# A change to a kernel

A Trainium2 kernel in raw Bass. Each change is traced through the code before it is run; then its result is given, and at the end why.

## The inputs

From the reference program:

~~~python
D_MODEL = 1024
BATCH = 1
SEQ = 256
DEPTH = 2
CHUNK = 64
HG_HEADS = 4
HG_DK = 128
HG_W = HG_HEADS * HG_DK
RET_HEADS = 4
RET_DK = 128
RET_DV = 256
RET_QK = RET_HEADS * RET_DK
RET_V = RET_HEADS * RET_DV
ML_HEADS = 4
ML_DK = 128
ML_DV = 256
ML_QK = ML_HEADS * ML_DK
ML_V = ML_HEADS * ML_DV
CONV_W = 4
D_FF = 4 * D_MODEL
EPS = 1e-6
GATE_CAP = 15.0
ROPE_BASE = 10000.0
N_EVEN = (DEPTH + 1) // 2
N_ODD = DEPTH // 2
EVEN_IN = 4 * HG_W + 2 * RET_QK + 2 * RET_V
EVEN_OUT = HG_W + RET_V
ODD_IN = 2 * ML_QK + 2 * ML_V + 2 * ML_HEADS
DEPTH_2 = 1
N_HEADS_ATTN = 8
HEAD_DIM = 64
ATTN_WIDTH = N_HEADS_ATTN * HEAD_DIM
MOBA_BLOCK = 256
MOBA_TOPK = 3
Q_CHUNK = 32
ROPE_THETA = 500000.0
ROT_DIM = HEAD_DIM // 4
CONV_WIDTH = 512
CONV_K = 3
N_BRANCH = 2
IN_COLS = 3 * ATTN_WIDTH + 3 * CONV_WIDTH + N_BRANCH * D_MODEL
N_GROUPS = 4
EXPERTS_PER_GROUP = 8
N_EXPERTS = N_GROUPS * EXPERTS_PER_GROUP
TOPK_IN_GROUP = 2
D_EXPERT = 512
MOE_BLOCK = 128
N_MOD = 6
def setup_inputs(seed=0):
    out = dict(first_inputs(seed))
    for name, value in second_inputs(seed + 1).items():
        if name != "x":
            out[name + "_2"] = value
    return out
def setup_inputs(seed=0):
    import zlib
    import numpy as np
    out = dict(_drawn_inputs(seed))
    spreads = {}
    factors = {'hg_lower_bound': 2.865,
     'od_conv_b': 6.742,
     'b_ada_2': 5.265,
     'g_norm1_2': 8.0,
     'g_norm2_2': 35.877,
     'g_q_2': 64.0,
     'g_k_2': 64.0,
     'conv_b_2': 64.0,
     'b_rg_2': 64.0,
     'b_re_2': 64.0,
     'w_pa_2': 3.709}
    for name, (base, spread) in spreads.items():
        noise = np.random.default_rng([zlib.crc32(name.encode()), seed]).standard_normal(out[name].shape)
        drawn = base * np.exp(spread * noise) if base else spread * noise
        out[name] = __import__('jax').numpy.asarray(drawn.astype(out[name].dtype))
    for name, factor in factors.items():
        out[name] = (out[name] * factor).astype(out[name].dtype)
    return out
~~~

## The kernel

This version passes the check below. Parts that the changes do not touch are left out, as marked.

~~~python
from contextlib import ExitStack
import numpy as np
import concourse.bass as bass
from concourse import mybir
F32 = mybir.dt.float32
ALU = mybir.AluOpType
ACT = mybir.ActivationFunctionType
AX = mybir.AxisListType
P = 128
T = 256
TT = T // P
D = 1024
KT = D // P
# ... lines 14 to 25 left out
BW = 4096
# ... lines 27 to 31 left out
B_EV_IN = 0
B_EV_OUT = B_EV_IN + EV_IN
B_MLP0 = B_EV_OUT + EV_OUT
B_OD_IN = B_MLP0 + MLP_B
B_OD_OUT = B_OD_IN + OD_IN
B_MLP1 = B_OD_OUT + OD_OUT
B_IN2 = B_MLP1 + MLP_B
B_PA = B_IN2 + 8
B_PB = B_IN2 + 10
B_IN2_AT = [B_IN2 + b for b in (0, 1, 2, 3, 4, 5, 6, 7, 9, 11)]
B_WO = B_IN2 + IN2 + PA + PB
B_MOE = B_WO + WO
ADA = 6
C_ID = 0
C_TRI = C_ID + P
C_CAU = C_TRI + P
C_NEG = C_CAU + P
C_SEL = C_NEG + 3 * P
C_CS2 = C_SEL + 4 * P
C_FIRST = C_CS2 + 4 * 8
C_ONE = C_FIRST + 8
C_PLACE = C_ONE + P
C_STEP = C_PLACE + 64
C_KEEP = C_STEP + 8
M_LEV = 0
M_DEC = M_LEV + 8 * P
M_CS = M_DEC + 4 * 3 * P
M_END = M_CS + 4 * 64
R_G = 0
R_CW = 32
R_CB = 64
R_G1, R_G2 = 72, 80
R_CW2 = 88
R_CB2 = 100
R_C = 104
R_END = 112
PROJ_BLOCKS = ([B_EV_IN + b for b in range(EV_IN)] + [B_OD_IN + b for b in range(OD_IN)]
               + B_IN2_AT)
SEVEN = ([B_EV_IN + b for b in (1, 2, 3, 8, 9)] + [B_OD_IN + b for b in (1, 2, 3, 5)]
         + B_IN2_AT[1:])
SUM_BUFS = ((0, 2, 3), (3, 0, 2), (2, 3, 0))
MIX_EV = [(6, 0, 1536, 0), (7, 1, 1536, 0), (4, 0, 4096, 4), (5, 0, 4608, 8), (6, 1, 4096, 4), (7, 1, 4608, 8)]
MIX_OD = [(4, 0, 2048, 0), (6, 1, 2048, 0), (5, 0, 2560, 4), (7, 1, 2560, 4)]
Y_BLOCKS = [B_EV_OUT + EV_OUT - 1, B_OD_OUT + OD_OUT - 1]
NGRP = FF // NB
AR_END = 14592
CAP = 32
GRP = 4
QUADS = NE // GRP
QB = 3 * GRP
MOE_BLOCKS = QUADS * QB
MOE_SLOTS = (10, 6, 7, 3, 1, 9, 5, 4, 2, 0, 8)
# ... lines 84 to 94 stand in the diff
    i = np.arange(P)
    s, t = i[:, None], i[None, :]
    keep = np.zeros((P, C_KEEP), np.float32)
    keep[:, C_ID:C_ID + P] = s == t
    keep[:, C_TRI:C_TRI + P] = (s <= t) & (s // CH == t // CH)
    keep[:, C_CAU:C_CAU + P] = s <= t
    neg = np.where(t > s, -BIG, 0.0)
    keep[:, C_NEG:C_NEG + P] = neg
    keep[:, C_NEG + 2 * P:C_NEG + 3 * P] = neg
    for h in range(4):
        keep[h, C_SEL + h * P:C_SEL + (h + 1) * P] = 1.0
    pos = np.arange(T, dtype=np.float32)
    half = 8
    inv = (500000.0 ** (-np.arange(0, 2 * half, 2, dtype=np.float32) / np.float32(2 * half))).astype(np.float32)
    ang = (pos[:, None] * inv[None, :]).astype(np.float32)
    for tt in range(TT):
        keep[:, C_CS2 + tt * 8:C_CS2 + tt * 8 + 8] = np.cos(ang[tt * P:(tt + 1) * P])
        keep[:, C_CS2 + 16 + tt * 8:C_CS2 + 16 + tt * 8 + 8] = np.sin(ang[tt * P:(tt + 1) * P])
    keep[:, C_FIRST:C_FIRST + 8] = np.arange(8, 0, -1)
    keep[:, C_ONE:C_ONE + P] = 1.0
    keep[:, C_PLACE:C_PLACE + 64] = np.arange(1, 65)
    keep[:, C_STEP:C_STEP + T // CAP] = np.arange(T // CAP) * CAP + 0.5
    mix = np.zeros((P, M_END), np.float32)
    mix[:, M_LEV:M_LEV + P] = s == t
    for n in range(7):
        m = 1 << n
        mix[:, M_LEV + (n + 1) * P:M_LEV + (n + 2) * P] = (
            (s // (2 * m) == t // (2 * m)) & (s // m % 2 == 0) & (t // m % 2 == 1))
    for h in range(4):
        lg = np.log1p(-np.exp2(-5.0 - h))
        at = M_DEC + h * 3 * P
        diag = np.where(s <= t, np.exp(lg * (t - s)), 0.0)
        mix[:, at:at + P] = diag
        mix[:, at + P:at + 2 * P] = np.exp(lg * (t + P - s))
        mix[:, at + 2 * P:at + 3 * P] = diag
    inv = (10000.0 ** (-np.arange(64, dtype=np.float32) / np.float32(64))).astype(np.float32)
    ang = (pos[:, None] * inv[None, :]).astype(np.float32)
    for tt in range(TT):
        mix[:, M_CS + tt * 64:M_CS + tt * 64 + 64] = np.cos(ang[tt * P:(tt + 1) * P])
        mix[:, M_CS + 128 + tt * 64:M_CS + 128 + tt * 64 + 64] = np.sin(ang[tt * P:(tt + 1) * P])
    return keep, mix
def block_program(nc, A, out):
    ctx = ExitStack()
    with ctx:
        sems = {}
        def sem(name):
            if name not in sems:
                sems[name] = ctx.enter_context(nc.semaphore(name))
            return sems[name]
        def sb(name, *shape):
            return ctx.enter_context(nc.sbuf_tensor(name, list(shape), F32))
        def sb_i(name, *shape):
            return ctx.enter_context(nc.sbuf_tensor(name, list(shape), mybir.dt.int32))
        X = sb("x_rows", P, TT, D)
        XH = sb("normalised", P, TT * D + KT * T)
        XN = XH[:, 0:TT * D].rearrange("p (t n) -> p t n", t=TT)
        HT = XH[:, TT * D:TT * D + KT * T].rearrange("p (k t) -> p k t", k=KT)
        PR = sb("proj_rows", P, TT, 10 * NB)
        W = sb("weights", P, WSLOTS, BW)
        AR = sb("arena", P, AR_END)
        W10 = sb("early_weights", P, BW)
# ... lines 156 to 159 left out
        MC = sb("mod_cols", P, 4, KT)
        GM = sb("gain_cols", P, 2, KT)
# ... lines 162 to 164 left out
        WR = sb("router_weights", P, KT, NG + NE)
        WG = sb("gate_weights", P, KT, 8)
        G4 = sb("gate_bias", 4, 4)
        PS = ctx.enter_context(nc.psum_tensor("PS", [P, 8, NB], F32))
# ... lines 169 to 177 left out
        K1 = 1024
# ... lines 179 to 216 left out
        AW = PRF[:, 6 * K1:10 * K1].rearrange("p (k n) -> p k n", k=KT)
# ... lines 218 to 245 left out
        LT = PRF[0:NG + NE, 2 * BW + D + 640:2 * BW + D + 640 + T]
        XG = X[:, 0, :].rearrange("p (k t) -> p k t", k=KT)
# ... lines 248 to 250 left out
        SEL1 = GA[:, 0, NB + T:D].rearrange("p (t e c) -> p t e c", t=TT, e=GRP)
        SELW = HN[:, 512:768].rearrange("p (t e c) -> p t e c", t=TT, e=GRP)
        YSB = PRF[:, 2 * BW:2 * BW + D]
# ... lines 254 to 261 left out
        def moe_slot(j):
            s = moe_block_slot(j)
            if s < WSLOTS:
                return W[:, s, :]
            if s < WSLOTS + 2:
                return PRF[:, (s - WSLOTS) * BW:(s - WSLOTS + 1) * BW]
            if s == WSLOTS + 4:
                return XH[:, 0:BW]
            if s == WSLOTS + 6:
                return W10[:, :]
            if s == WSLOTS + 5:
                return AR[:, 2 * K1:2 * K1 + BW]
            at = AR_END - (WSLOTS + 4 - s) * BW
            return AR[:, at:at + BW]
# ... lines 276 to 280 left out
        def fulls(b):
            return 16 * (b // SLOTS + 1)
        def n_type(w, at):
            return w[:, bass.ds(at, NB)].rearrange("(k p) n -> p k n", p=P)
        def k_type(w, at):
            return w[bass.ds(at, NB), :].rearrange("(k p) n -> p k n", p=P)
        def wn(s):
            return W[:, s, :].rearrange("p (k n) -> p k n", k=KT)
        def wk(s):
            return W[:, s, :].rearrange("p (k n) -> p k n", k=4)
        ROW_LOADS = [(R_G + 8 * (2 * l + i), 0, A["norm_g"][l, 2 * i].rearrange("(k p) -> k p", p=P))
                     for l in range(2) for i in range(2)]
        ROW_LOADS += [
            (R_CW, 0, A["od_conv_w"][0].rearrange("j (k p) -> (j k) p", p=P)),
            (R_CB, 0, A["od_conv_b"].rearrange("a (k p) -> (a k) p", p=P)),
            (R_G1, 0, A["g_norm1_2"].rearrange("a (k p) -> (a k) p", p=P)),
            (R_G2, 0, A["g_norm2_2"].rearrange("a (k p) -> (a k) p", p=P)),
            (R_CW2, 0, A["conv_w_2"][0].rearrange("j (k p) -> (j k) p", p=P)),
            (R_CB2, 0, A["conv_b_2"].rearrange("a (k p) -> (a k) p", p=P)),
            (R_C, 0, A["c_2"].rearrange("a (k p) -> (a k) p", p=P)),
            (0, P, A["b_ada_2"].rearrange("a (k p) -> (a k) p", p=P)),
        ]
        def row_loads(queue, loads):
            for at, col, src in loads:
                queue.dma_start(ROWS[at:at + src.shape[0], col:col + P], src).then_inc(sem("rows_in"), 16)
        def small_loads(ld):
            ld("head_in", HN[:, 0:128], A["ev_hg_norm_g"][0].partition_broadcast(P))
            ld("head_in", HN[:, 128:384], A["ev_ret_norm_g"][0].partition_broadcast(P))
            ld("head_in", HN[:, 384:640], A["od_ml_norm_g"][0].partition_broadcast(P))
            ld("head_in", HN[:, 640:704], A["g_q_2"][0].partition_broadcast(P))
            ld("head_in", HN[:, 704:768], A["g_k_2"][0].partition_broadcast(P))
            ld("router_in", RB[:, 0:NG], A["b_rg_2"][0].partition_broadcast(P))
            ld("router_in", RB[:, NG:NG + NE], A["b_re_2"][0].partition_broadcast(P))
            ld("router_in", WR[:, :, 0:NG], A["w_rg_2"][0].rearrange("(k p) n -> p k n", p=P))
            ld("router_in", WR[:, :, NG:NG + NE], A["w_re_2"][0].rearrange("(k p) n -> p k n", p=P))
            ld("gate_in", WG[:, :, :], A["od_w_in"][0, :, 6 * NB:6 * NB + 8].rearrange("(k p) n -> p k n", p=P))
            for g in range(2):
                ld("gate_in", G4[:, g:g + 1], A["od_gate_b"][0, g].rearrange("(h a) -> h a", a=1))
        block = ctx.enter_context(nc.Block())
        @block.sync
        def _(sp):
            def load(b, src):
                s = slot_of(b)
                if b >= SLOTS:
                    sp.wait_ge(sem("block_used"), b - SLOTS + 1)
                sp.dma_start(W[:, s, :].rearrange("p (k n) -> p k n", n=src.shape[2]), src)\
                  .then_inc(sem(f"slot{s}_full"), 16)
            xv = A["x"][0].rearrange("(t p) n -> p t n", p=P)
            sp.dma_start(IDN, A["keep"][:, 0:P]).then_inc(sem("const_in"), 16)
            for tt in range(TT):
                sp.dma_start(X[:, tt, :], xv[:, tt, :]).then_inc(sem(f"x{tt}_in"), 16)
            def ld(name, dst, src):
                sp.dma_start(dst, src).then_inc(sem(name), 16)
# ... lines 334 to 344 stand in the diff
                if b == 0:
                    ld("lb_in", LB, A["hg_lower_bound"].partition_broadcast(P))
                elif b == 2:
                    row_loads(nc.sync, ROW_LOADS[1:])
                    ld("mix_in", MX, A["mix"])
                    ld("mix_in", CK[:, P:C_KEEP], A["keep"][:, P:C_KEEP])
                elif b == 3:
                    small_loads(ld)
            for b in range(EV_OUT):
                load(B_EV_OUT + b, k_type(A["ev_w_out"][0], b * NB))
            def mlp_loads(l, base):
                w1, w2 = A["mlp_w1"][l], A["mlp_w2"][l]
                for b in range(MLP_B):
                    if b < NGRP:
                        load(base + b, n_type(w1, b * NB))
                    else:
                        load(base + b, k_type(w2, (b - NGRP) * NB))
                    if l == 0 and b == 2:
                        ld("ga_in", GA[:, 0, :], A["b_ada_2"][0, 2 * D:3 * D].partition_broadcast(P))
                        ld("ga_in", GA[:, 1, :], A["b_ada_2"][0, 5 * D:6 * D].partition_broadcast(P))
                    if 3 <= b < 3 + ADA:
                        j = ADA * l + b - 3
                        sp.wait_ge(sem("ada_free"), j + 1)
                        sp.dma_start(AW, n_type(A["w_ada_2"][0], j * NB)).then_inc(sem("ada_full"), 16)
            mlp_loads(0, B_MLP0)
            for b in range(OD_IN):
                load(B_OD_IN + b, n_type(A["od_w_in"][0], b * NB))
            for b in range(OD_OUT):
                load(B_OD_OUT + b, k_type(A["od_w_out"][0], b * NB))
            mlp_loads(1, B_MLP1)
            expert_load(0)
            for b in range(8):
                load(B_IN2_AT[b], n_type(A["w_in_2"][0], b * NB))
            load(B_PA, k_type(A["w_pa_2"][0], 0))
            load(B_IN2_AT[8], n_type(A["w_in_2"][0], 8 * NB))
            load(B_PB, k_type(A["w_pb_2"][0], 0))
            load(B_IN2_AT[9], n_type(A["w_in_2"][0], 9 * NB))
            for b in range(WO):
                load(B_WO + b, k_type(A["w_o_2"][0], b * NB))
            def slot_free(j, before):
                sp.wait_ge(sem("block_used"), before + (B_MOE + (j - NSLOT) // GRP * GRP + GRP))
            def last_load(x, half):
                e, at = NE - GRP + x, slice(half * NB, (half + 1) * NB)
# ... lines 388 to 397 stand in the diff
                    last_load(x, 0)
                for x in range(GRP):
                    last_load(x, 1)
            sp.wait_ge(sem("block_used"), B_PB + 1)
            expert_load(1)
            expert_load(2)
            sp.wait_ge(sem("block_used"), B_IN2_AT[9] + 1)
            expert_load(3)
            expert_load(4)
            sp.wait_ge(sem("part_sum"), len(SEVEN))
            expert_load(5)
            sp.wait_ge(sem("merged"), 2)
            expert_load(6)
            sp.wait_ge(sem("mg_T"), 3)
            expert_load(7)
            for c in range(2):
                sp.wait_ge(sem("block_used"), B_WO + c + 1)
# ... lines 415 to 426 stand in the diff
                for tt in range(TT):
                    sp.wait_ge(sem(f"x_final{tt}"), half + 1)
                    sp.dma_start(out_v[:, tt, at], X[:, tt, at]).then_inc(sem("out_stored"), 16)
            sp.wait_ge(sem("out_stored"), 64)
        @block.gpsimd
        def _(pool):
            powers = [0]
            def power(a, b, n, name, count):
                powers[0] += 1
                pool.wait_ge(sem(name), count)
                nc.gpsimd.tensor_scalar(ST[:, a:b], ST[:, a:b], 1.0 / n, EPS, ALU.mult, ALU.add)\
                    .then_inc(sem("mean_ready"), 1)
                pool.wait_ge(sem("mean_ready"), powers[0])
                nc.gpsimd.tensor_tensor(ST[:, a:b], ST[:, a:b], ST[:, 192:192 + b - a], ALU.pow)\
                    .then_inc(sem("rstd_ready"), 1)
            def mean_power(at, other, name, count):
                powers[0] += 1
                pool.wait_ge(sem(name), count)
                more = EPS if other is None else ST[:, other:other + 1]
                nc.gpsimd.tensor_scalar(ST[:, at:at + 1], ST[:, at:at + 1], more, 0.0 if other is None else EPS,
                                        ALU.add, ALU.add).then_inc(sem("mean_ready"), 1)
                pool.wait_ge(sem("mean_ready"), powers[0])
                nc.gpsimd.tensor_tensor(ST[:, at:at + 1], ST[:, at:at + 1], ST[:, 192:193], ALU.pow)\
                    .then_inc(sem("rstd_ready"), 1)
            def norm_powers(n):
                mean_power(0, None, "x_sq", 3 * n + 1)
                mean_power(1, 4, "x_sq", 3 * n + 3)
            def y_powers(r):
                mean_power(2, None, "y_sq", 3 * r + 1)
                mean_power(3, 5, "y_sq", 3 * r + 3)
            def gains(r, name, count):
                pool.wait_ge(sem(name), count)
                nc.gpsimd.dma_start(GB, A["norm_g"][r // 2, 1 + 2 * (r % 2)].partition_broadcast(P))\
                    .then_inc(sem("gain_in"), 16)
            nc.gpsimd.memset(ST[:, 192:224], -0.5).then_inc(sem("half_ready"), 1)
            pool.wait_ge(sem("half_ready"), 1)
            norm_powers(0)
            pool.wait_ge(sem("hg_kT"), 2)
            pool.wait_ge(sem("mix_in"), 32)
            for n in range(8):
                pool.wait_ge(sem("hg_exp"), n + 1)
                if n >= 2:
                    pool.wait_ge(sem("hg_prod"), n)
                nc.gpsimd.tensor_tensor(KS[n % 2], KTT, EX[n % 2].rearrange("p (a b) -> p a b", a=4),
                                        ALU.mult).then_inc(sem("hg_ks"), 1)
            pool.wait_ge(sem("proj_taken"), 6)
            x = PR[:, :, 2048:3072].rearrange("p t (h x d) -> p t h x d", x=2, d=64)
            r = RR.rearrange("p t (h x d) -> p t h x d", x=2, d=64)
            t1 = PR[:, 1, 0:512].rearrange("p (h d) -> p h d", h=8)
            t2 = PR[:, 1, 512:1024].rearrange("p (h d) -> p h d", h=8)
            steps = [0]
            def rope_step(out_, in0, in1, op):
# ... lines 479 to 512 left out
        def _(pe):
# ... lines 514 to 535 left out
            def proj_block(b, norm=None):
                s, n = slot_of(b), proj_n[0]
                pe.wait_ge(sem(f"slot{s}_full"), fulls(b))
                if n >= 2:
                    pe.wait_ge(sem("proj_taken"), n - 1)
                for tt in range(TT):
# ... lines 542 to 546 left out
                    for k in range(KT):
                        last = mm(PS[:, 2 * (n % 2) + tt, :], HT[:, k, tt * P:(tt + 1) * P], wn(s)[:, k, :],
                                  start=(k == 0), stop=(k == KT - 1))
                last.then_inc(sem("block_used"), 1)
                proj_n[0] += 1
            def seven_block(b):
# ... lines 553 to 559 left out
                def product(at, lhs, rhs, first):
                    for k in range(4):
                        last = mm(at, lhs[:, k, :], rhs[:, k, :], start=(first and k == 0), stop=(k == 3),
                                  skip_group_check=not first)
                    return last
                pe.wait_ge(sem(f"slot{s}_full"), fulls(b))
# ... lines 566 to 591 left out
            def out_block(b, lhs, k0, first, last_k, bank=0, mark=True, tile1=()):
                s = slot_of(b)
                pe.wait_ge(sem(f"slot{s}_full"), fulls(b))
                def step(tt, kk, n):
                    return mm(PS[:, bank + 2 * tt + n, :], lhs[:, k0 + kk, tt * P:(tt + 1) * P],
                              wk(s)[:, kk, n * NB:(n + 1) * NB],
                              start=(first and kk == 0), stop=(last_k and kk == 3))
# ... lines 599 to 712 left out
            def values(col, n, dens=None, tile0=None):
                pe.wait_ge(sem("score_p"), 4 * n)
                for tt in range(TT):
                    for h in range(4):
                        v = slice(col + h * RV_D, col + (h + 1) * RV_D)
# ... lines 718 to 736 left out
            def mlp(l, base, norm):
                keep_warm(7, 5)
                transpose_stream(norm)
                for g in range(NGRP):
                    b, h = base + g, g % 2
                    s = slot_of(b)
                    pe.wait_ge(sem(f"slot{s}_full"), fulls(b))
                    if g >= 2:
                        pe.wait_ge(sem("hid_relu"), 2 * (NGRP * l + g - 1))
                    for j in range(4):
                        for k in range(KT):
                            if g == 0 and j == 0 and k % 4 == 0:
                                pe.wait_ge(sem("hT_ready"), 4 * norm + 3 + k // 4)
                            last = mm(PS[:, 4 + 2 * h + j // 2, (j % 2) * T:(j % 2 + 1) * T],
                                      wn(s)[:, k, j * P:(j + 1) * P], HT[:, k, :],
                                      start=(k == 0), stop=(k == KT - 1))
# ... lines 753 to 762 left out
                top, low = slice(0, P), slice(P, T)
                for g in range(NGRP):
                    b, e = base + NGRP + g, g % 2
                    w = wk(slot_of(b))
                    pe.wait_ge(sem(f"slot{slot_of(b)}_full"), fulls(b))
# ... lines 768 to 787 left out
            for g in range(2):
                for k in range(KT):
                    last = mm(PS[0:4, 7, g * T:(g + 1) * T], WG[:, k, 4 * g:4 * g + 4], HT[:, k, :],
                              start=(k == 0), stop=(k == KT - 1))
# ... lines 792 to 838 left out
            def logits(h):
                pr = slice(64 * (h % 2), 64 * (h % 2) + 64)
# ... lines 841 to 858 left out
            for tt in range(TT):
                for h in range(AH):
                    o = PS[:, 6 + tt, h * AD:(h + 1) * AD]
                    v = slice(1024 + h * AD, 1024 + (h + 1) * AD)
# ... lines 863 to 893 left out
            open_rows(0)
            keep_warm(7, 2)
            transpose_stream(5, 1)
            pe.wait_ge(sem("router_in"), 64)
            for tt in range(TT):
                for k in range(KT):
                    if k == 0:
                        pe.wait_ge(sem("hT_ready"), 16 + TT + tt + 1)
                    elif k == 4:
                        pe.wait_ge(sem("hT_high"), TT + tt + 1)
                    last = mm(PS[0:NG + NE, 4 + tt, 0:P], WR[:, k, :], HT[:, k, tt * P:(tt + 1) * P],
                              start=(k == 0), stop=(k == KT - 1))
                last.then_inc(sem("router_raw"), 1)
            quad(6, [HT[:, j, 0:P] for j in range(4)]).then_inc(sem("h2_raw"), 1)
            pe.wait_ge(sem("router_taken"), 2)
            for tt in range(TT):
                last = nc.tensor.transpose(PS[:, 4, tt * 64:tt * 64 + NG + NE], LT[:, tt * P:(tt + 1) * P],
                                           IDN[0:NG + NE, 0:NG + NE])
            last.then_inc(sem("router_raw"), 1)
            quad(7, [HT[:, 4 + j, 0:P] for j in range(4)]).then_inc(sem("h2_raw"), 1)
            for half in range(2):
                pe.wait_ge(sem("h2_rows"), half + 1)
                quad(6 + half, [HT[:, 4 * half + j, P:T] for j in range(4)]).then_inc(sem("h2_raw"), 1)
            pe.wait_ge(sem("x_new"), 15)
            open_rows(1)
            pe.wait_ge(sem("router_taken"), TT + 1)
            keep_warm(5, 1)
            pe.wait_ge(sem("chosen"), 1)
            mm(PS[:, 4, 0:NE], CK[:, C_CAU:C_CAU + P], SEL[:, 0, :], start=True, stop=True)
            mm(PS[:, 4, NE:2 * NE], ONE, SEL[:, 0, :], start=True, stop=False)
            mm(PS[:, 4, NE:2 * NE], CK[:, C_CAU:C_CAU + P], SEL[:, 1, :], start=False, stop=True)
            mm(PS[:, 4, 64:64 + NE], ONE, SEL[:, 0, :], start=True, stop=False)
            mm(PS[:, 4, 64:64 + NE], ONE, SEL[:, 1, :], start=False, stop=True).then_inc(sem("places_raw"), 1)
            pe.wait_ge(sem("h2_rows"), 4)
            def gather():
                for dt in range(KT):
                    for tt in range(TT):
                        last = mm(PS[:, 6 + dt // 4, (dt % 4) * P:(dt % 4 + 1) * P], H2R[:, tt, dt * P:(dt + 1) * P],
                                  SEL1[:, tt, :, :], start=(tt == 0), stop=(tt == TT - 1))
                    if dt % 4 == 3:
                        last.then_inc(sem("ex_gather"), 1)
            def scatter(half, last_quad=False):
                for tt in range(TT):
                    last = mm(PS[:, 2 * tt + half, :], SWT[:, tt * P:(tt + 1) * P], YSB[:, half * NB:(half + 1) * NB],
                              start=False, stop=last_quad, skip_group_check=True)
                    if last_quad:
                        last.then_inc(sem(f"moe_half{half}"), 1)
            def quad_of_experts(q, r):
                n = r * QUADS + q
                last_quad = q == QUADS - 1
                def arrived(kind):
                    for x in range(GRP):
# ... lines 946 to 963 stand in the diff
                    pe.wait_ge(sem("ex_y1"), n)
                    for half in range(2):
                        scatter(half)
                pe.wait_ge(sem("ex_hid"), n + 1)
                for j in range(4):
                    last = nc.tensor.transpose(PS[:, 4, j * P:(j + 1) * P], HIDR[:, j * P:(j + 1) * P], IDN)
                last.then_inc(sem("ex_T"), 1)
                pe.wait_ge(sem("ex_weights"), n + 1)
                for tt in range(TT):
                    last = nc.tensor.transpose(PS[:, 5, tt * P:(tt + 1) * P],
                                               SELW[:, tt, :, :].rearrange("p e c -> p (e c)"), IDN)
                last.then_inc(sem("ex_swT_raw"), 1)
                if not last_quad:
                    pe.wait_ge(sem("ex_places"), n + 2)
                    gather()
                pe.wait_ge(sem("ex_hT"), n + 1)
                if not last_quad:
                    arrived(2)
                for half in range(2):
                    if last_quad:
                        if half:
                            pe.wait_ge(sem("ex_swT"), n + 1)
                            pe.wait_ge(sem("ex_y0"), n + 1)
                            scatter(0, True)
                            keep_warm(4, 1)
                        pe.wait_ge(sem(f"last{half}_full"), r * (16 * GRP) + 16 * GRP)
                    else:
                        pe.wait_ge(sem(("ex_xg0", "ex_xg1")[half]), n + 2)
                    for kk in range(4):
                        for x in range(GRP):
                            w = moe_slot(q * QB + 2 * GRP + x).rearrange("p (k n) -> p k n", k=4)
                            last = mm(PS[CAP * x:CAP * (x + 1), 6 + half, :], HIDT[:, kk, CAP * x:CAP * (x + 1)],
                                      w[:, kk, half * NB:(half + 1) * NB], start=(kk == 0), stop=(kk == 3),
                                      tile_position=(0, CAP * x))
                    if half == 0:
                        last.then_inc(sem("ex_y_raw"), 1)
                last.then_inc(sem("block_used"), GRP)
            def expert_round(r):
                pe.wait_ge(sem("ex_places"), r * QUADS + 1)
                gather()
                for q in range(QUADS):
                    quad_of_experts(q, r)
                pe.wait_ge(sem("ex_y1"), r * QUADS + QUADS)
                scatter(1, True)
            expert_round(0)
            n_rounds = rounds(pe)
            with pe.If(n_rounds > 1):
                with pe.Fori(1, n_rounds) as r:
                    expert_round(r)
        @block.scalar
        def _(act):
            a = nc.scalar.activation
# ... lines 1016 to 1021 left out
            def evac(cols, func, scale=1.0):
                n = n_proj[0]
                act.wait_ge(sem("block_used"), PROJ_BLOCKS[n] + 1)
                src = PS[:, 2 * (n % 2):2 * (n % 2) + 2, :]
                a(PR[:, :, cols:cols + NB], src, func, scale=scale).then_inc(sem("proj_taken"), 1)
                n_proj[0] += 1
                act.wait_ge(sem("proj_taken"), n + 1)
            def part(b, i):
# ... lines 1030 to 1032 left out
                src = PS[:, bank + 1, T:NB] if i == 1 else PS[:, bank, 0:T]
                act.wait_ge(sem("proj_part"), 5 * m + i + 1)
                a(part_rows(b)[:, at:at + T], src, ACT.Copy).then_inc(sem("part_read"), 1)
# ... lines 1036 to 1050 left out
            LEFT, RIGHT = slice(0, NB), slice(NB, D)
            PIECES = ((0, slice(0, D), 0), (1, LEFT, 1), (1, RIGHT, 4))
# ... lines 1053 to 1109 left out
            def squares(src, dst, wait, v, name):
                act.wait_ge(sem(wait), v)
                a(dst, src, ACT.Square).then_inc(sem(name), 1)
# ... lines 1113 to 1120 left out
            def shifted_norm(n):
                for tt in range(TT):
                    act.wait_ge(sem("xT_ready"), 4 * n + 2 * tt + 2)
                    for k in range(4, KT):
# ... lines 1125 to 1171 left out
            def mlp_square(l):
                for i, (tt, at, to) in enumerate(((0, slice(0, D), 2), (1, RIGHT, 5), (1, LEFT, 3))):
# ... lines 1174 to 1211 left out
            def head_squares(tt):
                act.wait_ge(sem("ml_o"), tt + 1)
                for h in range(4):
                    at = slice(h * RV_D, (h + 1) * RV_D)
# ... lines 1216 to 1302 left out
            for q in range(4):
                tt, half = q // 2, q % 2
                act.wait_ge(sem("h2_raw"), q + 1)
                a(H2R[:, tt, :].rearrange("t (k p) -> t p k", k=KT)[:, half * 64:(half + 1) * 64, :],
                  PS[:, 6 + half, :].rearrange("t (p k) -> t p k", k=KT), ACT.Copy).then_inc(sem("h2_rows"), 1)
# ... lines 1308 to 1314 left out
            def quad_of_experts(n, last_quad):
                act.wait_ge(sem("block_used"), n * QB + (B_MOE + GRP))
# ... lines 1317 to 1336 left out
        def _(dve):
# ... lines 1338 to 1341 left out
                ins.then_inc(sem("dve_step"), 1)
                dve.wait_ge(sem("dve_step"), chain[0])
# ... lines 1344 to 1351 left out
            def norm(gain, shift=None):
# ... lines 1353 to 1359 left out
                for q in range(4):
                    tt, half = q // 2, q % 2
                    dst = HT[:, 4 * half:4 * half + 4, tt * P:(tt + 1) * P]
                    src = PS[:, 4 + q, :].rearrange("p (k t) -> p k t", k=4)
                    if shift is None:
                        dve.wait_ge(sem("xT_ready"), 4 * n + q + 1)
                        v.tensor_tensor(dst, src, colb(gain[:, 4 * half:4 * half + 4], P), ALU.mult)\
                            .then_inc(sem("hT_ready"), 1)
                    elif half == 0:
                        dve.wait_ge(sem("xT_ready"), 4 * n + q + 1)
                        for j in range(4):
                            k = 4 * half + j
                            last = v.tensor_scalar(dst[:, j, :], src[:, j, :], gain[:, k:k + 1], shift[:, k:k + 1],
# ... lines 1373 to 1375 left out
            def residual(r):
                LEFT, RIGHT = slice(0, NB), slice(NB, D)
# ... lines 1378 to 1385 left out
                scaled(0, slice(0, D), 1)
                rstd()
                added(0, slice(0, D), 1)
                first, second = (RIGHT, LEFT) if r % 2 else (LEFT, RIGHT)
                scaled(1, first, 2)
# ... lines 1391 to 1407 left out
            def col_sums(b):
# ... lines 1409 to 1412 left out
                dve.wait_ge(sem(f"slot{s}_full"), fulls(b))
# ... lines 1414 to 1442 left out
            def head_norm(src, sq, groups, width, g, gate, tmp, name, value, gate_at=None):
                v.tensor_reduce(ST[:, 16:16 + groups], sq, AX.X, ALU.add).then_inc(sem("sums_ready"), 1)
                rstd()
                link(v.tensor_tensor(tmp, src, colb(ST[:, 16:16 + groups], width), ALU.mult))
# ... lines 1447 to 1513 left out
            def masked(n):
                dve.wait_ge(sem("hg_prod"), n + 1)
                bank = 4 + 2 * (n % 2)
                src = PS[:, bank:bank + 2, :].rearrange("p b (h t) -> p (b h) t", h=4)
                mask = midb(MX[:, M_LEV + n * P:M_LEV + (n + 1) * P], 8)
                if n == 0:
                    tell(v.tensor_tensor(SC, src, mask, ALU.mult), "hg_masked", 1)
                else:
                    t = TMP.rearrange("p (g t) -> p g t", g=8)
                    link(v.tensor_tensor(t, src, mask, ALU.mult))
# ... lines 1524 to 1563 left out
            def hidden_sums(l, g):
# ... lines 1565 to 1567 left out
                at = slice(2 * g, 2 * g + 2)
# ... lines 1569 to 1572 left out
            def weight_sums(l, base, g):
# ... lines 1574 to 1577 left out
                dve.wait_ge(sem(f"slot{s}_full"), fulls(b))
# ... lines 1579 to 1584 left out
            def ada_sums(j):
# ... lines 1586 to 1588 left out
                for k in range(1, KT):
                    step = v.scalar_tensor_tensor(acc, AW[:, k, :], CS[:, k:k + 1], acc, ALU.mult, ALU.add)
                    if k < KT - 1:
# ... lines 1592 to 1752 left out
            for h in range(AH):
# ... lines 1754 to 1756 left out
                if h % 4 == 3:
                    hs = slice(h - 3, h + 1)
# ... lines 1759 to 1813 left out
                    y = PS[:, 2 * tt:2 * tt + 2, :].rearrange("p a b -> p (a b)")[:, at]
                    link(v.tensor_tensor(XN[:, tt, at], y, GA[:, 0, at], ALU.mult))
                    tell(v.tensor_tensor(X[:, tt, at], X[:, tt, at], XN[:, tt, at], ALU.add), "x_new", 13 + i)
            gated_residual(((0, slice(0, D), "y_done", 5), (1, slice(0, NB), "y_done", 6),
                            (1, slice(NB, D), "block_used", B_WO + WO)))
            norm(GM[:, 1, :], MC[:, 2, :])
            for tt in range(TT):
                dve.wait_ge(sem("router_raw"), tt + 1)
                v.tensor_copy(LT[:, tt * P:(tt + 1) * P], PS[0:NG + NE, 4 + tt, 0:P]).then_inc(sem("router_taken"), 1)
            dve.wait_ge(sem("router_raw"), TT + 1)
            scratch = PRF[:, 2 * BW + D:2 * BW + 2 * D]
            L = scratch[:, 0:TT * (NG + NE)].rearrange("p (t n) -> p t n", t=TT)
            link(v.tensor_tensor(L, PS[:, 4, 0:128].rearrange("p (t n) -> p t n", t=2)[:, :, 0:NG + NE],
                                 midb(RB[:, :], TT), ALU.add))
            dve.sem_inc(sem("router_taken"), 1)
            gl = L[:, :, 0:NG]
            el = L[:, :, NG:NG + NE].rearrange("p t (g e) -> p t g e", g=NG)
            def st(at, a, b, c=1):
                at += 128
                flat = scratch[:, at:at + a * b * c]
                if c == 1:
                    return flat.rearrange("p (a b) -> p a b", a=a)
                return flat.rearrange("p (a b c) -> p a b c", a=a, b=b)
            def first_max(x, width, mx, hot):
                link(v.tensor_reduce(mx, x, AX.X, ALU.max))
                link(v.tensor_tensor(hot, x, colb(mx, width), ALU.is_equal))
                link(v.tensor_tensor(hot, hot, midb(CK[:, C_FIRST:C_FIRST + width], TT), ALU.mult))
                link(v.tensor_reduce(ST[:, 140:142], hot, AX.X, ALU.max))
                link(v.tensor_tensor(hot, hot, colb(ST[:, 140:142], width), ALU.is_equal))
            hg = st(0, TT, NG)
            first_max(gl, NG, ST[:, 64:66], hg)
            tell(v.tensor_tensor(ST[:, 72:80].rearrange("p (t g) -> p t g", t=TT), gl, colb(ST[:, 64:66], NG),
                                 ALU.subtract), "r_rows", 1)
            sel = st(64, TT, EG, NG)
            for tt in range(TT):
                link(v.tensor_tensor(sel[:, tt, :, :], el[:, tt, :, :].rearrange("p g e -> p e g"),
                                     midb(hg[:, tt, :], EG), ALU.mult))
            le = st(192, TT, EG)
            link(v.tensor_reduce(le, sel, AX.X, ALU.add))
            h1, h2 = st(256, TT, EG), st(320, TT, EG)
            first_max(le, EG, ST[:, 66:68], h1)
            link(v.scalar_tensor_tensor(le, h1, -BIG, le, ALU.mult, ALU.add))
            first_max(le, EG, ST[:, 68:70], h2)
            tell(v.tensor_tensor(ST[:, 96:98], ST[:, 68:70], ST[:, 66:68], ALU.subtract), "r_rows", 2)
            link(v.tensor_tensor(st(384, TT, EG), h1, h2, ALU.add))
            for tt in range(TT):
                link(v.tensor_tensor(SEL[:, tt, :].rearrange("p (g e) -> p g e", g=NG), colb(hg[:, tt, :], EG),
                                     midb(st(384, TT, EG)[:, tt, :], NG), ALU.mult))
            dve.sem_inc(sem("chosen"), 1)
            PLACE = CK[:, C_PLACE:C_PLACE + CAP].unsqueeze(1).unsqueeze(1).to_broadcast([P, TT, GRP, CAP])
            def of_quad(table, i):
                return table[:, :, bass.ds(i * GRP, GRP)].unsqueeze(3).to_broadcast([P, TT, GRP, CAP])
            def places(i):
# ... lines 1867 to 1874 stand in the diff
            dve.sem_inc(sem("rounds"), 1)
            dve.wait_ge(sem("r_exp"), 2)
            link(v.tensor_reduce(ST[:, 100:102], ST[:, 80:88].rearrange("p (t g) -> p t g", t=TT), AX.X, ALU.add))
            link(v.tensor_scalar(ST[:, 102:104], ST[:, 98:100], 1.0, None, ALU.add))
            link(v.tensor_tensor(ST[:, 102:104], ST[:, 102:104], ST[:, 100:102], ALU.mult))
            link(v.reciprocal(ST[:, 102:104], ST[:, 102:104]))
            link(v.tensor_tensor(ST[:, 98:100], ST[:, 98:100], ST[:, 102:104], ALU.mult))
            link(v.tensor_tensor(h1, h1, colb(ST[:, 102:104], EG), ALU.mult))
            link(v.tensor_tensor(h2, h2, colb(ST[:, 98:100], EG), ALU.mult))
            link(v.tensor_tensor(h1, h1, h2, ALU.add))
            for tt in range(TT):
                link(v.tensor_tensor(CWC[:, tt, :].rearrange("p (g e) -> p g e", g=NG), colb(hg[:, tt, :], EG),
                                     midb(h1[:, tt, :], NG), ALU.mult))
            def weights(n, i):
                dve.wait_ge(sem("ex_places"), n + 1)
                v.tensor_tensor(SELW, SEL1, of_quad(CWC, i), ALU.mult).then_inc(sem("ex_weights"), 1)
            def take_gather(n):
                dve.wait_ge(sem("ex_gather"), n * 2 + 2)
                v.tensor_copy(XG[:, 4:8, :], PS[:, 7, :].rearrange("p (k t) -> p k t", k=4))\
                    .then_inc(sem("ex_xg1"), 1)
            def quad_of_experts(n, i, last_quad):
                dve.wait_ge(sem("ex_silu"), n + 1)
                dve.wait_ge(sem("block_used"), n * QB + (B_MOE + 2 * GRP))
                v.tensor_tensor(HIDR.rearrange("s (k p) -> s p k", k=4), SGU.rearrange("s (p k) -> s p k", k=4),
                                PS[:, 5, :].rearrange("s (p k) -> s p k", k=4), ALU.mult).then_inc(sem("ex_hid"), 1)
                if not last_quad:
                    dve.wait_ge(sem("ex_weights"), n + 1)
                    places(i + 1)
                dve.wait_ge(sem("ex_swT_raw"), n + 1)
                v.tensor_copy(SWT, PS[:, 5, 0:T]).then_inc(sem("ex_swT"), 1)
                if not last_quad:
                    weights(n + 1, i + 1)
                    take_gather(n + 1)
                dve.wait_ge(sem("ex_y_raw"), n + 1)
                v.tensor_tensor(YSB[:, 0:NB], PS[:, 6, :], GA[:, 1, 0:NB], ALU.mult).then_inc(sem("ex_y0"), 1)
                dve.wait_ge(sem("block_used"), n * QB + (B_MOE + QB))
                v.tensor_tensor(YSB[:, NB:D], PS[:, 7, :], GA[:, 1, NB:D], ALU.mult).then_inc(sem("ex_y1"), 1)
            def next_round(r):
                v.tensor_scalar(RK, RK, -float(CAP), None, ALU.add).then_inc(sem("next_places"), 1)
                dve.wait_ge(sem("next_places"), r + 1)
                places(0)
            weights(0, 0)
            take_gather(0)
            with dve.Fori(0, QUADS - 1) as i:
                quad_of_experts(i, i, False)
            quad_of_experts(QUADS - 1, QUADS - 1, True)
            next_round(0)
            n_rounds = rounds(dve)
            with dve.If(n_rounds > 1):
                with dve.Fori(1, n_rounds) as r:
                    weights(r * QUADS, 0)
                    take_gather(r * QUADS)
# ... lines 1927 to 1937 left out
def kernel(**inputs):
# ... lines 1939 to 1946 left out
    for name, a in arrays.items():
        A[name[3:]] = nc.dram_tensor(name, a.shape, F32, kind="ExternalInput").ap()
    out = nc.dram_tensor("out", (1, T, D), F32, kind="ExternalOutput").ap()
# ... lines 1950 to 1952 left out
~~~

## The check

Each version is built for the chip and then run in the instruction-level simulator with its race detector on. The run must end, and the outputs must be finite and agree with the reference within bounds. A version can fail by a data race, a semaphore race, a deadlock, NaN or inf, wrong values, a read of memory that it has not written, or a refusal by the build. The simulator fills memory that was never written with NaN and refuses most reads of bytes that still belong to an earlier tile. The race detector takes semaphore waits and drains, with what follows from them, as order. Queue order serves between TensorE's matmuls and transposes, except in the row-tile case below; on another engine it does not order a compute instruction's write after an earlier compute instruction's read, whatever the distance. It also counts as data races, when nothing orders them, two engines on one PSUM bank and 32-partition quadrant, reads included; two matmuls from different row tiles of one tiling mode into one bank and quadrant; and two Pool instructions in which different Q7 cores both read or both write the same 16 partitions, the cores being counted from each operand's start partition. A wait on an engine's compute instruction covers its earlier compute instructions. Most reads of SBUF or PSUM bytes last written under another tensor's name are refused, padding included.

## Change 1, to the kernel above

~~~diff
--- before.py
+++ after.py
@@ -84,11 +84,13 @@
 NSLOT = len(MOE_SLOTS)
 def moe_block_slot(j):
     return MOE_SLOTS[j % NSLOT]
+def moe_loads(j):
+    return 2 if NSLOT <= j < NSLOT + GRP else 1
 def moe_fulls(j):
-    return len([i for i in range(j) if moe_block_slot(i) == moe_block_slot(j)])
+    return sum(moe_loads(i) for i in range(j + 1) if moe_block_slot(i) == moe_block_slot(j))
 LAST_SLOTS = tuple(moe_block_slot(j) for j in range(MOE_BLOCKS - GRP, MOE_BLOCKS))
 def moe_slot_fills(s):
-    return len([i for i in range(MOE_BLOCKS) if moe_block_slot(i) == s])
+    return sum(moe_loads(i) for i in range(MOE_BLOCKS) if moe_block_slot(i) == s)
 def ring_fulls(s):
     return len([b for b in range(B_MOE) if b % SLOTS == s]) if s < SLOTS else 0
 def shape_constants():
@@ -334,11 +336,11 @@
             w1f = A["w1_2"][0].rearrange("e d f -> (e d) f")
             w3f = A["w3_2"][0].rearrange("e d f -> (e d) f")
             w2f = A["w2_2"][0].rearrange("e d f -> (e d) f")
-            def expert_load(j):
+            def expert_load(j, at=slice(0, BW)):
                 q, kind, x = j // QB, j % QB // GRP, j % GRP
                 e = q * GRP + x
                 src = (w1f[e * D:(e + 1) * D], w3f[e * D:(e + 1) * D], w2f[e * DE:(e + 1) * DE])[kind]
-                sp.dma_start(moe_slot(j), src.rearrange("(p k) n -> p (k n)", p=P))\
+                sp.dma_start(moe_slot(j)[:, at], src.rearrange("(p k) n -> p (k n)", p=P)[:, at])\
                   .then_inc(sem(f"slot{moe_block_slot(j)}_full"), 16)
             for b in range(EV_IN):
                 load(B_EV_IN + b, n_type(A["ev_w_in"][0], b * NB))
@@ -388,10 +390,17 @@
                 src = w2f[e * DE:(e + 1) * DE].rearrange("(p k) n -> p k n", p=P)
                 dst = moe_slot(MOE_BLOCKS - GRP + x).rearrange("p (k n) -> p k n", k=4)
                 sp.dma_start(dst[:, :, at], src[:, :, at]).then_inc(sem(f"last{half}_full"), 16)
-            def round_loads(first, before):
-                for j in range(first, MOE_BLOCKS - GRP):
-                    if j >= NSLOT:
-                        slot_free(j, before)
+            def round_loads(first, before, r):
+                for j in range(first, NSLOT):
+                    expert_load(j)
+                sp.wait_ge(sem("first_rows"), r + 1)
+                for j in range(NSLOT, NSLOT + GRP):
+                    expert_load(j, slice(0, K1))
+                for j in range(NSLOT, NSLOT + GRP):
+                    slot_free(j, before)
+                    expert_load(j, slice(K1, BW))
+                for j in range(NSLOT + GRP, MOE_BLOCKS - GRP):
+                    slot_free(j, before)
                     expert_load(j)
                 for x in range(GRP):
                     slot_free(MOE_BLOCKS - GRP + x, before)
@@ -415,12 +424,12 @@
                 expert_load(8 + c)
             sp.wait_ge(sem("h2_raw"), 4)
             expert_load(10)
-            round_loads(NSLOT, 0)
+            round_loads(NSLOT, 0, 0)
             n_rounds = rounds(sp)
             with sp.If(n_rounds > 1):
                 with sp.Fori(1, n_rounds) as r:
                     sp.wait_ge(sem("block_used"), r * MOE_BLOCKS + B_MOE)
-                    round_loads(0, r * MOE_BLOCKS)
+                    round_loads(0, r * MOE_BLOCKS, r)
             out_v = out[0].rearrange("(t p) n -> p t n", p=P)
             for half in range(2):
                 at = slice(half * NB, (half + 1) * NB)
@@ -946,18 +955,21 @@
                         j = q * QB + kind * GRP + x
                         s = moe_block_slot(j)
                         fills = moe_slot_fills(s) - (0 if s not in LAST_SLOTS else 1)
-                        pe.wait_ge(sem(f"slot{s}_full"), r * (16 * fills) + 16 * (ring_fulls(s) + moe_fulls(j) + 1))
+                        pe.wait_ge(sem(f"slot{s}_full"), r * (16 * fills) + 16 * (ring_fulls(s) + moe_fulls(j)))
                 pe.wait_ge(sem("ex_xg0"), n + 1)
-                pe.wait_ge(sem("ex_xg1"), n + 1)
                 for kind in range(2):
                     arrived(kind)
                     if q:
                         pe.wait_ge(sem(("ex_hT", "ex_swT")[kind]), n)
                     for k in range(KT):
+                        if kind == 0 and k == KT // 2:
+                            pe.wait_ge(sem("ex_xg1"), n + 1)
                         for x in range(GRP):
                             w = moe_slot(q * QB + kind * GRP + x).rearrange("p (k n) -> p k n", k=KT)
                             last = mm(PS[CAP * x:CAP * (x + 1), 4 + kind, :], XG[:, k, CAP * x:CAP * (x + 1)],
                                       w[:, k, :], start=(k == 0), stop=(k == KT - 1), tile_position=(0, CAP * x))
+                        if q == 0 and kind == 0 and k == 1:
+                            last.then_inc(sem("first_rows"), 1)
                     last.then_inc(sem("block_used"), GRP)
                 if q:
                     pe.wait_ge(sem("ex_y0"), n)
@@ -1867,8 +1879,8 @@
                 v.tensor_tensor(SEL1, PLACE, of_quad(RK, i), ALU.is_equal).then_inc(sem("ex_places"), 1)
             dve.wait_ge(sem("places_raw"), 1)
             link(v.tensor_tensor(RK, PS[:, 4, 0:2 * NE].rearrange("p (t e) -> p t e", t=TT), SEL, ALU.mult))
+            places(0)
             link(v.tensor_reduce(ST[:, 0:1], PS[:, 4, 64:64 + NE], AX.X, ALU.max))
-            places(0)
             link(v.tensor_scalar(ST[:, 4:12], CK[:, C_STEP:C_STEP + T // CAP], ST[:, 0:1], None, ALU.is_lt))
             link(v.tensor_reduce(ST[:, 1:2], ST[:, 4:12], AX.X, ALU.add))
             link(v.tensor_copy(RNDS[:, :], ST[:, 1:2]))
~~~

### Trace

1. The hunks in order:
 - Helpers: `moe_loads(j)` gives 2 for j = 11..14 and 1 otherwise. `moe_fulls` becomes inclusive, and `moe_slot_fills` counts loads.
 - `expert_load` takes a column slice `at` of the slot and of the source.
 - `round_loads` takes `r`, waits on the new semaphore `first_rows`, and loads blocks 11..14 in two pieces: columns 0..1023, then 1024..4095.
 - Both calls pass a round number.
 - PE in `quad_of_experts`: the `+ 1` leaves the `slot{s}_full` wait. The `ex_xg1` wait moves to kind 0, k = 4. `first_rows` is incremented at q = 0, kind 0, k = 1. PSUM banks 4 and 5 are written here.
 - DVE: `places(0)` moves above the `tensor_reduce` that reads PSUM bank 4 at columns 64..95.

2. Slot counts. MOE_BLOCKS = 8 * 12 = 96 and NSLOT = 11. Blocks 0..3 sit in slots 10, 6, 7, 3, and so do blocks 11..14.
 - `moe_fulls(0)` = 1, where the old form gave 0 plus 1.
 - `moe_fulls(11)` = 1 + 2 = 3, and `moe_fulls(22)` = 4. The wait for block 11 is 16 * (ring + 3), which needs both pieces in full.
 - Slot 10 holds j = 0, 11, ..., 88, so nine blocks and ten loads: 160 per round, matching `r * (16 * fills)`.
 - Blocks 92..95 have j % 11 = 4..7, so `LAST_SLOTS` is 1, 9, 5, 4. None is a doubled slot, and the subtraction of 1 stays right.

3. Two DMAs of one slot may be in flight on one semaphore. Can a wait be met by the wrong ones? The value 16 * (ring + 2) is never waited on. The block 0 wait at 16 * (ring + 1) comes before `first_rows`, and the first piece is issued only after it. Block 22 is issued after `slot_free(22)`: (22 - 11) // 4 * 4 + 4 = 12, so `block_used` at B_MOE + 12, by which time PE has consumed block 11. The full count therefore names its DMAs, and no semaphore race arises here.

4. Does the first piece overwrite weights still in use? The slot is seen as `"p (k n) -> p k n", k=KT`, with n = 512, so k = 0 and 1 are columns 0..1023, exactly `slice(0, K1)`. The increment sits after the x loop at k = 1, on the matmul of x = 3. A wait on it covers the earlier PE instructions, and the Trainium skill's TensorE page says matmuls complete in program order. The remaining k = 2..7 read columns 1024..4095, which load only after `slot_free(j, before)`, i.e. `block_used` at before + B_MOE + 4, raised by the last matmul of kind 0. The pieces are disjoint from the live reads.

5. Shapes of the slices. For w1 and w3 the source is [1024, 512] seen as [128, 4096]; for w2 it is [512, 1024], also seen as [128, 4096]. The two pieces are 1024 and 3072 contiguous floats per partition and together fill the slot. Block 11 is w2 (kind 2, x = 3), blocks 12..14 are w1 of quad 1, and both views tile columns the same way. `K1` is set before these calls. The destination names are unchanged.

6. Deadlock? In round 0 the SP queue reaches `first_rows >= 1` having issued blocks 0..10. PE needs only blocks 0..3, `ex_xg0` and `ex_places` to reach k = 1. It needs blocks 4..7 for kind 1, and block 11 for kind 2; block 11's second piece needs only kind 0 to finish. In round r the first eleven blocks go out after `block_used >= r * MOE_BLOCKS + B_MOE`, then the wait is r + 1, and each round adds one increment because of `q == 0`. For r = 1 the target is 2, reached by the second round. No cycle appears.

7. The moved `ex_xg1` wait, for data. DVE writes `XG[:, 4:8, :]`, the other half is signalled by `ex_xg0`, and k = 0..3 read only planes 0..3. At k = 4 the wait stands before the first read of planes 4..7, and kind 1 follows in program order. The data dependence holds.

8. What else did that early wait order? It was an increment by `take_gather` on DVE, so it covered every earlier DVE instruction. Kind 0 writes PS bank 4, all four quadrants, since x = 0..3 gives partitions 0..127.
 - For q ≥ 1, bank 4 is protected by the `ex_hT` wait at n, still present at kind 0; bank 5 by `ex_swT`.
 - For q = 0 in round 0, the `if q:` skips those waits. The earlier bank 4 readers are on DVE: the RK product over `PS[:, 4, 0:2 * NE]` and the maximum over `PS[:, 4, 64:64 + NE]`.

9. Is the maximum ordered before PE's first bank 4 write? DVE now runs: RK product (linked), `places(0)` raising `ex_places` to 1, then `tensor_reduce(ST[:, 0:1], PS[:, 4, 64:64 + NE], ...)`. A wait for `ex_places >= 1` covers the RK product but not the later reduce. The earlier order put the reduce, with its `link`, ahead of `places(0)`, so `ex_places` covered it.
 PE's path in round 0 is: `ex_places >= 1`; `gather()` into banks 6 and 7; `ex_xg0 >= 1`; `arrived(0)`; then `mm(PS[CAP * x:..., 4 + kind, :], ...)` at k = 0 into bank 4. `arrived(0)` waits on DMAs of blocks 0..3, whose issue depends on `merged`, `block_used` and similar, all prior to the router.

10. Could `ex_xg0` carry the missing order? Its producer lies in left-out lines. DVE writes `XG[:, 4:8, :]` from bank 7, so the other half's copy from bank 6 naturally follows `ex_gather`, which comes from PE after `ex_places`. The printed DVE signals between the reduce and `take_gather(0)` are `dve_step`, `rounds` and `ex_weights`. The ones the exponentials need, `r_rows` 1 and 2, precede the reduce. No printed line makes `ex_xg0` depend on anything after it. The printed wait before kind 0 that did so, `ex_xg1`, now falls at k = 4, after the bank 4 writes of k = 0..3.

11. So the DVE read of bank 4 and the PE writes at k = 0..3 of quad 0 are unordered. The addresses overlap too: PE writes columns 0..511, the reduce reads 64..95. The Trainium skill's PSUM page says a TensorE write and a VectorE read of one bank and quadrant must be kept apart, with no arbitration by the hardware. In time the gather of 16 matmuls and a copy probably outlasts a 32-column reduce, so values may well come out right; a detector working from semaphore order still counts the pair.

12. Other effects of moving `places(0)`: it reads RK after its `link` and writes `SEL1`, which the reduce and the round count do not touch. `weights(0, 0)` still waits for `ex_places`. In later rounds DVE reads bank 4 nowhere before kind 0, and the PE transposes in bank 4 were evacuated under `ex_hT`. Nothing further arises.

13. Weighing: the split loads, counts and `first_rows` all close. The two reorderings together remove both covers of the bank 4 maximum, on every schedule as far as semaphore order goes. The forecast is a data race between DVE's `tensor_reduce` on PS bank 4 and PE's first expert matmuls there. The one remaining doubt is an unseen wait behind `ex_xg0`.

Verdict before the run: it fails with a data race (chance of passing: 10 in 100).

### Result

The version failed with a data race.

~~~text
PsumBankConflict: PSUM bank conflict (core 0): PE WRITE(PS) and the earlier DVE READ(PS) both use PSUM bank 4, partitions 0-31, and nothing orders them: the earlier instruction is DVE instruction #670 and engine PE is only synchronized with DVE instructions through #669.
Prior Instruction I-8117 : DVE TensorReduce out=[dt.float32@stats_set:[[256, 128], [1, 1]]] in=[dt.float32@PS_set+2112:[[4096, 128], [1, 32]]] op=AluOpType.max axis=AxisListType.X  update:S[dve_step]++1
Current Instruction I-3409 :  PE Matmult wait:S[slot3_full]>=16 out=[dt.float32@PS_set+2048:[[4096, 32], [1, 512]]] in=[dt.float32@early_weights_set:[[4096, 128], [1, 512]], dt.float32@x_rows_set:[[2048, 128], [1, 32]]] start_tensor_calc=True stop_tensor_calc=False tile_size=(128, 32) tile_position=(0, 0) 
Prior Instruction Traceback:
  File
~~~

## Trying a fix

Steps 9 to 11 found this: DVE #670 is the `tensor_reduce` on bank 4, PE knows DVE through #669, likely `places(0)`, and I-3409 is the first kind 0 matmul. PE needs a signal behind the reduce, after `gather()`, so both reorderings stay.

~~~diff
--- before.py
+++ after.py
@@ -1014,4 +1014,5 @@
                 pe.wait_ge(sem("ex_places"), r * QUADS + 1)
                 gather()
+                pe.wait_ge(sem("most_taken"), 1)
                 for q in range(QUADS):
                     quad_of_experts(q, r)
@@ -1882,4 +1883,5 @@
             places(0)
             link(v.tensor_reduce(ST[:, 0:1], PS[:, 4, 64:64 + NE], AX.X, ALU.max))
+            dve.sem_inc(sem("most_taken"), 1)
             link(v.tensor_scalar(ST[:, 4:12], CK[:, C_STEP:C_STEP + T // CAP], ST[:, 0:1], None, ALU.is_lt))
             link(v.tensor_reduce(ST[:, 1:2], ST[:, 4:12], AX.X, ALU.add))
~~~

`link` makes DVE wait for the reduce before `most_taken` rises, so the PE wait orders the reduce before every bank 4 write of quad 0. DVE reaches the increment without anything from the gather, so no cycle appears, and the count stays 1 in later rounds, where the wait passes. The risks are one more semaphore against an unseen total and a fault in the split loads that the first message hid; steps 2 to 6 make the latter unlikely. Chance of passing: 88 in 100.

The patched version passed the check.

The run confirms that one signal behind the reduce, awaited before quad 0's first bank 4 write, orders the pair; the patched version was not run on a chip. The patch cures the fault and keeps both reorderings, at the price of one more semaphore and a PE wait that only round 0 needs. Putting the linked reduce back before `places(0)` would also mend it, but would give up that reordering. No hunk was tested alone.

## Why change 1 failed

The rule comes from the check's text: two engines on one PSUM bank and 32-partition quadrant need an order, and a wait on an engine's compute instruction covers that instruction, its engine's earlier compute instructions, and what those had themselves waited for, not later ones. Before the change the bank 4 maximum stood, linked, ahead of `places(0)`, so `ex_places` covered it, and `ex_xg1` before kind 0 covered it a second time.

On a chip (not run) no wait holds the write back. The Trainium skill's PSUM page says an actual overlap raises `PSUM_COLLISION` and spoils reads, but the gather and its copy in between make overlap unlikely, so harm is possible, not shown.

The trace in hindsight. Steps 8 to 10 decided it. One phrase in step 9 is false: blocks 0..3's "issue depends on `merged`". `merged` gates `expert_load(6)`; blocks 1 to 3 follow `block_used` waits at `B_PB + 1` and `B_IN2_AT[9] + 1`, and block 0 follows `mlp_loads(1, B_MLP1)`. The finding is unaffected.

Step 10 rested on the left-out producer of `ex_xg0`; the message settles that doubt, since nothing PE had waited on reached the reduce. Step 11's remark on timing is a guess, not run. The trace named no second fault, and the patched version, which keeps the split loads, bears out in the check that their counts and waits close.

To carry over. When a change signals earlier on one engine or delays a wait on another, list every access that the signal or the wait no longer covers. Check that some remaining order covers it before the other engine first touches the same PSUM bank and quadrant, or the same bytes where one of the two writes.
